# A change to a kernel

A Trainium2 kernel in Tile. Each change is traced through the code before it is run; then its result is given, and at the end why.

## The inputs

From the reference program:

~~~python
D_MODEL = 1024
BATCH = 1
SEQ = 2048
DEPTH = 1
GRID_W = 64
CTX_LEN = 256
N_MIXERS = 4
N_MOD = 6
EPS = 1e-6
FFN_HIDDEN = -(-8 * D_MODEL // (3 * 256)) * 256
GLA_HEADS = 4
GLA_QK = D_MODEL // 2
GLA_VD = D_MODEL
GLA_DK = GLA_QK // GLA_HEADS
GLA_DV = GLA_VD // GLA_HEADS
GLA_RANK = 16
GLA_GATE_NORM = 16.0
GLA_CHUNK = 64
GLA_IN = 2 * GLA_QK + GLA_VD + D_MODEL + 2 * GLA_RANK
HY_SHORT = 3
HY_BANDS = 16
HY_EMB = 1 + 2 * HY_BANDS
HY_FILTER_DIM = 64
HY_DECAY_TARGET = 1e-2
HY_FAST_DECAY = 0.3
HY_SLOW_DECAY = 1.5
ML_HEADS = 4
ML_INNER = 2 * D_MODEL
ML_DH = ML_INNER // ML_HEADS
ML_BLOCK = 4
ML_NBLOCKS = ML_INNER // ML_BLOCK
ML_CONV = 3
ML_CHUNK = 64
S5_GROUP = 16
S5_GROUPS = D_MODEL // S5_GROUP
S5_STATE = 64
S5_DT_MIN = 1e-3
S5_DT_MAX = 1e-1
N_GLA = (DEPTH + 3) // N_MIXERS
N_HY = (DEPTH + 2) // N_MIXERS
N_ML = (DEPTH + 1) // N_MIXERS
N_S5 = DEPTH // N_MIXERS
kernel_name = 'hybrid_gla_hyena_mlstm_s5_trunk'
~~~

The reference program's inputs, by name, type and shape:

~~~text
x: float32 [1, 2048, 1024]
c: float32 [1, 1024]
ctx: float32 [1, 256, 1024]
c_ctx: float32 [1024]
mod_w: float32 [1, 1024, 6144]
mod_b: float32 [1, 6144]
norm_g: float32 [1, 4, 1024]
ffn_w_in: float32 [1, 1024, 5632]
ffn_w_out: float32 [1, 2816, 1024]
gla_w_in: float32 [1, 1024, 3104]
gla_w_gate: float32 [1, 2, 16, 512]
gla_b_gate: float32 [1, 2, 512]
gla_norm_g: float32 [1, 256]
gla_w_out: float32 [1, 1024, 1024]
hy_w_in: float32 [0, 1024, 3072]
hy_conv_w: float32 [0, 3, 3072]
hy_conv_b: float32 [0, 3072]
hy_f_w1: float32 [0, 33, 64]
hy_f_b1: float32 [0, 64]
hy_f_w2: float32 [0, 64, 64]
hy_f_b2: float32 [0, 64]
hy_f_w3: float32 [0, 64, 2048]
hy_f_freq: float32 [0, 64]
hy_f_bias: float32 [0, 1024]
hy_w_out: float32 [0, 1024, 1024]
ml_w_in: float32 [0, 1024, 4096]
ml_conv_w: float32 [0, 3, 2048]
ml_conv_b: float32 [0, 2048]
ml_w_q: float32 [0, 512, 4, 4]
ml_w_k: float32 [0, 512, 4, 4]
ml_w_v: float32 [0, 512, 4, 4]
ml_w_gates: float32 [0, 2, 6144, 8]
ml_b_gates: float32 [0, 2, 8]
ml_norm_g: float32 [0, 2048]
ml_skip: float32 [0, 2048]
ml_w_out: float32 [0, 2048, 1024]
s5_lam_re: float32 [0, 2, 64, 64]
s5_lam_im: float32 [0, 2, 64, 64]
s5_log_dt: float32 [0, 2, 64]
s5_b_re: float32 [0, 64, 64, 16]
s5_b_im: float32 [0, 64, 64, 16]
s5_c_re: float32 [0, 64, 16, 64]
s5_c_im: float32 [0, 64, 16, 64]
s5_d: float32 [0, 1024]
s5_w_glu: float32 [0, 1024, 2048]
~~~

## The kernel

This version passes the check below. Parts that the changes do not touch are left out, as marked.

~~~python
from contextlib import ExitStack
import concourse.bass as bass
from concourse import mybir
from concourse.masks import make_identity
from concourse._compat import with_exitstack
F32 = mybir.dt.float32
F32R = mybir.dt.float32r
I32 = mybir.dt.int32
AF = mybir.ActivationFunctionType
ALU = mybir.AluOpType
PSUM = bass.MemoryType.PSUM
DRAM = bass.MemoryType.DRAM
D = 1024
S = 2048
SC = 256
F = 2816
H = 4
DK = 128
DV = 256
EPS = 1e-6
KT = D // 128
GT = 512
NG = S // GT
NC_ = S // 128
FT = F // 128
NFP = FT // 2
P1, P2, P3, P4, P5, P6, P7 = range(7)
CHAIN = (P1, P2, P6, P7, P5, P4, P3)
@with_exitstack
def trunk(ctx, tc, x, cx, modw, cols, rows, consts, wqkr, wv, wvg, wgate, wout, w1, w2, out):
    nc = tc.nc
    sync = nc.sync
    st = nc.sync
    cst = ctx.enter_context(tc.tile_pool(name="cst", bufs=1))
    dram = ctx.enter_context(tc.tile_pool(name="dram", bufs=1, space=DRAM))
    q_d = [dram.tile([H, 128, GT], F32, name=f"q_d{g}") for g in range(NG)]
    k_d = [dram.tile([H, 128, GT], F32, name=f"k_d{g}") for g in range(NG + 1)]
    v_d = [dram.tile([4, 128, D], F32, name=f"v_d{g}") for g in range(NG + 1)]
    r_d = [dram.tile([KT, 128, GT], F32, name=f"r_d{g}") for g in range(NG)]
    T_d = [[dram.tile([4, 128, GT], F32, name=f"T_d{p}{i}") for i in range(7)] for p in range(2)]
    S_d = [[dram.tile([NFP, 128, GT], F32, name=f"S_d{p}{i}") for i in range(7)] for p in range(2)]
    W_d = [dram.tile([NFP, 128, 512], F32, name=f"W_d{i}") for i in range(7)]
    l1_d = [dram.tile([128, D], F32, name=f"l1_d{c}") for c in range(NC_)]
    op_d = [dram.tile([128, D], F32, name=f"op_d{c}") for c in range(NC_)]
    ub_d = [dram.tile([128, D], F32, name=f"ub_d{c}") for c in range(NC_)]
    qb_d = [dram.tile([128, H, 128], F32, name=f"qb_d{c}") for c in range(NC_)]
    ident = cst.tile([128, 128], F32, name="ident")
    make_identity(nc, ident)
    col = cst.tile([128, 100], F32, name="col")
    sync.dma_start(out=col, in_=cols)
    ones = cst.tile([128, 128], F32, name="ones")
    nc.gpsimd.memset(ones, 1.0)
    nhalf = cst.tile([128, 4], F32, name="nhalf")
    nc.gpsimd.memset(nhalf, -0.5)
    mcol = cst.tile([128, 3, 3, KT], F32, name="mcol")
    A_d = [dram.tile([1, D], F32, name=f"A_d{j}") for j in range(2)]
    lnDb = cst.tile([128, NC_ + 2, H, 2], F32, name="lnDb")
    fb = cst.tile([128, NC_, H], F32, name="fb")
    pT = ExitStack()
    tbp = pT.enter_context(tc.tile_pool(name="tbp", bufs=1))
    Tb = tbp.tile([128, H, DV], F32, name="Tb")
    def split(src, hi, lo, e_hi="act"):
        if e_hi == "act":
            nc.scalar.copy(out=hi, in_=src)
        else:
            nc.vector.tensor_copy(out=hi, in_=src)
        nc.vector.tensor_sub(out=lo, in0=src, in1=hi.bitcast(F32))
    def rstd_of(pool, ss, n, width, tag):
        m = pool.tile([128, n], F32, name="m" + tag, tag="m" + tag, bufs=3)
        nc.gpsimd.tensor_scalar(out=m, in0=ss, scalar1=1.0 / width, scalar2=EPS, op0=ALU.mult, op1=ALU.add)
        rs = pool.tile([128, n], F32, name="r" + tag, tag="r" + tag, bufs=3)
        nc.gpsimd.tensor_tensor(out=rs, in0=m, in1=nhalf[:, 0:n], op=ALU.pow)
        return rs
    def mm3(ps, ahi, alo, bhi, blo, start, stop):
        nc.tensor.matmul(out=ps, lhsT=ahi, rhs=bhi, start=start, stop=False)
        nc.tensor.matmul(out=ps, lhsT=ahi, rhs=blo, start=False, stop=False)
        nc.tensor.matmul(out=ps, lhsT=alo, rhs=bhi, start=False, stop=stop)
    def norm_tile(pool, src, rtag):
        junk = pool.tile([128, D], F32, name="xh", tag="xh", bufs=4)
        ss = pool.tile([128, 1], F32, name="ss", tag="ss", bufs=3)
        nc.scalar.activation(out=junk, in_=src, func=AF.Square, accum_out=ss)
        rs = rstd_of(pool, ss, 1, float(D), rtag)
        nc.vector.tensor_scalar_mul(out=junk, in0=src, scalar1=rs[:, 0:1])
        return junk
    def transp_mod(psp, ptag, nb, xhs, k, dst, sc, sh):
        n = len(xhs)
        tp = psp.tile([128, 512], F32, name="tp", tag=ptag, bufs=nb)
        for t in range(n):
            nc.tensor.transpose(out=tp[:, 128 * t:128 * t + 128], in_=xhs[t][:, 128 * k:128 * k + 128], identity=ident)
        nc.scalar.activation(out=dst, in_=tp[:, 0:128 * n], func=AF.Identity, scale=sc, bias=sh)
    p1 = ExitStack()
    p1t = ExitStack()
    hk = p1t.enter_context(tc.tile_pool(name="hk", bufs=2, side="right"))
    wp = p1t.enter_context(tc.tile_pool(name="wp", bufs=2, side="right"))
    c1 = p1.enter_context(tc.tile_pool(name="c1", bufs=1))
    hp = p1.enter_context(tc.tile_pool(name="hp", bufs=2))
    def norm_rows(src, nt):
        xhs = []
        for t in range(nt):
            xt = hp.tile([128, D], F32, name="xt", tag="xt", bufs=2)
            sync.dma_start(out=xt, in_=src[128 * t:128 * t + 128, :])
            xhs.append(norm_tile(hp, xt, "a"))
        return xhs
    silu = cst.tile([128, 2, KT], F32, name="silu")
# ... lines 105 to 111 left out
    with tc.tile_pool(name="pro", bufs=1) as pro, tc.tile_pool(name="prop", bufs=1, space=PSUM) as prop:
        pm = [prop.tile([128, 512], F32, name=f"pm{n}") for n in range(3)]
        macc = [pro.tile([128, 512], F32, name=f"macc{a}") for a in range(2)]
        for k in range(KT):
            mw = pro.tile([128, 2048], F32, name="mw", tag="mw", bufs=4)
# ... lines 117 to 129 left out
        mrow = pro.tile([2, 1536], F32, name="mrow")
        for n in range(3):
            nc.scalar.copy(out=mrow[:, 512 * n:512 * n + 512], in_=pm[n][0:2, :])
        pmc = prop.tile([128, 16, 2], F32, name="pmc")
        pmd = prop.tile([128, 2, 4, 2], F32, name="pmd")
# ... lines 135 to 145 left out
    gp = p1.enter_context(tc.tile_pool(name="gp", bufs=1, reuse_waits="tile"))
    ps1 = p1t.enter_context(tc.tile_pool(name="ps1", bufs=1, space=PSUM, reuse_waits="tile"))
    psg = p1.enter_context(tc.tile_pool(name="psg", bufs=1, space=PSUM, reuse_waits="tile", side="right"))
    mask = [c1.tile([128, 128], I32, name=f"mask{z}") for z in range(2)]
    rst = c1.tile([128, 4, 129], F32, name="rst")
    gcs = c1.tile([128, 4, 129], F32, name="gcs")
# ... lines 152 to 154 left out
    Tf = gp.tile([128, H, DV], F32, name="Tf")
    glt = [c1.tile([128, 128], F32R, name=f"glt{i}") for i in range(4)]
    for i in range(4):
        nc.vector.tensor_copy(out=glt[i][:, 96:128], in_=ones[:, 0:32])
    glrS = [c1.tile([128, GT], F32R, name=f"glrS{i}") for i in range(2)]
    wg = [c1.tile([128, 512], F32R, name=f"wg{z}") for z in range(2)]
    def load_consts():
        ctf = hp.tile([128, D], F32, name="ctf", tag="xt", bufs=2)
# ... lines 163 to 165 left out
        for z in range(2):
            t1 = hp.tile([128, D], F32, name="t1", tag="xt", bufs=2)
# ... lines 168 to 173 left out
    def make_h(xhs, nt, a):
        hi = [hk.tile([128, GT], F32R, name="hhi", tag="hhi", bufs=10) for k in range(KT)]
        lo = [hk.tile([128, GT], F32R, name="hlo", tag="hlo", bufs=10) for k in range(KT)]
        n = 128 * nt
        for k in range(KT):
            hf = hp.tile([128, GT], F32, name="hf", tag="hf", bufs=2)
            transp_mod(ps1, "tp", 2, xhs, k, hf[:, 0:n], mcol[:, a, 1, k:k + 1], mcol[:, a, 0, k:k + 1])
            split(hf[:, 0:n], hi[k][:, 0:n], lo[k][:, 0:n], "dve")
        return hi, lo
    def load_vg(src):
        w = wp.tile([128, 4, 288], F32, name="wfg", tag="wf", bufs=2)
        sync.dma_start(out=w, in_=src)
        hi = wp.tile([128, 4, 320], F32R, name="whig", tag="whi", bufs=3)
        lo = wp.tile([128, 4, 256], F32R, name="wlog", tag="wlo", bufs=3)
        nc.scalar.copy(out=hi[:, :, 0:288], in_=w)
        nc.vector.tensor_sub(out=lo, in0=w[:, :, 0:256], in1=hi[:, :, 0:256].bitcast(F32))
        nc.vector.tensor_sub(out=hi[:, :, 288:320], in0=w[:, :, 256:288], in1=hi[:, :, 256:288].bitcast(F32))
        return hi, lo
    def load_w(src, tag, wpool, width=1024):
        nb = 5 if tag else 3
        if wpool is wp:
            w = wpool.tile([128, 1152], F32, name="wf", tag="wf", bufs=2)[:, 0:width]
            sync.dma_start(out=w, in_=src)
            hi = wpool.tile([128, 1280], F32R, name="whi", tag="whi", bufs=3)[:, 0:width]
        else:
            w = wpool.tile([128, width], F32, name="wf" + tag, tag="wf" + tag, bufs=2)
            sync.dma_start(out=w, in_=src)
            hi = wpool.tile([128, width], F32R, name="whi" + tag, tag="whi" + tag, bufs=nb)
        lo = wpool.tile([128, width], F32R, name="wlo" + tag, tag="wlo" + tag, bufs=nb)
# ... lines 203 to 205 left out
    def evac(dst, src):
        ev[0] += 1
        if ev[0] % 2:
            nc.scalar.copy(out=dst, in_=src)
        else:
            nc.vector.tensor_copy(out=dst, in_=src)
    def col_proj(src, h, n, dst):
        whi, wlo = load_w(src, "", wp)
        ps = ps1.tile([128, 512], F32, name="pj", tag="pj", bufs=2)
        for k in range(KT):
            mm3(ps[:, 0:n], whi[:, 128 * k:128 * k + 128], wlo[:, 128 * k:128 * k + 128], h[0][k][:, 0:n], h[1][k][:, 0:n],
                k == 0, k == KT - 1)
        sb = hk.tile([128, GT], F32, name="stg", tag="stg", bufs=2)
        evac(sb[:, 0:n], ps[:, 0:n])
        st.dma_start(out=dst, in_=sb[:, 0:n])
    def proj_v(h, g, dq, tp, cache):
# ... lines 222 to 224 left out
        ps = ps1.tile([128, 2, 256], F32, name="pj", tag="pj", bufs=2)
# ... lines 226 to 232 left out
        sb = hk.tile([128, 2, 256], F32, name="stg", tag="stg", bufs=2)
# ... lines 234 to 240 left out
    def proj_vg(h, g, tp, cache):
# ... lines 242 to 245 left out
        sb = hk.tile([128, 2, 256], F32, name="stg", tag="stg", bufs=2)
        for t2 in range(2):
            t = 2 * tp + t2
            ps = ps1.tile([128, 512], F32, name="pj", tag="pj", bufs=2)
# ... lines 250 to 260 left out
            gs = hk.tile([128, 32], F32, name="gs", tag="gs", bufs=2)
# ... lines 262 to 267 left out
        def turn():
            tps = ps1.tile([128, 512], F32, name="tpg", tag="tp", bufs=2)
            for t2 in range(2):
                nc.tensor.transpose(out=tps[:, 128 * t2:128 * t2 + 128], in_=glt[2 * (tp % 2) + t2].bitcast(F32), identity=ident)
            nc.vector.tensor_copy(out=glrS[i][:, 256 * tp:256 * tp + 256], in_=tps[:, 0:256])
# ... lines 273 to 275 left out
    def gtile(shape, name):
        return psg.tile(shape, F32, name=name, tag="ga", bufs=4)
    def gates(g, cp, z):
# ... lines 279 to 282 left out
        gc = NC_ if g == NG else 4 * g + 2 * cp
        if z == 0:
            d["lnDf"] = gp.tile([128, 2, H, 2], F32, name="lnDf", tag="lnDf", bufs=3)
        flat = lambda t: t.rearrange("p n t -> p (n t)")
        cs = gp.tile([128, 2 * H, 129], F32, name=f"cs{z}", tag=f"cs{z}", bufs=2)
        for hh in range(2):
# ... lines 289 to 294 left out
            ab = gp.tile([128, 4, 128], F32, name="ab", tag="ab", bufs=2)
# ... lines 296 to 302 left out
        mid = gp.tile([128, 2 * H, 1], F32, name="mid", tag="mid", bufs=2)
# ... lines 304 to 311 left out
    def put_fb(gc, ln1):
        nc.vector.tensor_add(out=fb[:, gc, :], in0=ln1, in1=lnDb[:, gc, :, 0])
        x = nc.scalar.activation(out=fb[:, gc, :], in_=fb[:, gc, :], func=AF.Exp)
        last["exp"] = getattr(x, "ins", x)
    def gla_stages(g, i, c, first):
        is_ctx = g == NG
        gc = (NC_ + c) if is_ctx else 4 * g + c
        e = {}
        def s0():
            e["kc"] = gp.tile([128, H, 128], F32, name="kc", tag="kc", bufs=1)
            sync.dma_start(out=e["kc"], in_=k_d[g][:, :, 128 * c:128 * c + 128].rearrange("h p t -> p h t"))
            if not is_ctx:
                e["qc"] = gp.tile([128, H, 128], F32, name="qc", tag="qc", bufs=1)
                sync.dma_start(out=e["qc"], in_=q_d[g][:, :, 128 * c:128 * c + 128].rearrange("h p t -> p h t"))
            e["vc"] = gp.tile([128, D], F32, name="vc", tag="vc", bufs=1)
# ... lines 327 to 340 left out
        def s1():
            e["ks"], e["qs"] = [], []
            for z in range(2):
                eq = gp.tile([128, H, 128], F32, name="eq", tag="eq", bufs=2) if not is_ctx else None
                ek = gp.tile([128, H, 128], F32, name="ek", tag="ek", bufs=2)
# ... lines 346 to 357 left out
                if z == 0:
                    if prev["lnDf"] is not None:
                        fz = gp.tile([128, H], F32, name="fz", tag="fz", bufs=2)
# ... lines 361 to 368 left out
            e["vhi"] = gp.tile([128, D], F32R, name="vhi", tag="vhi", bufs=1)
            e["vlo"] = gp.tile([128, D], F32R, name="vlo", tag="vlo", bufs=1)
            split(e["vc"], e["vhi"], e["vlo"])
        def s2():
            e["pm"] = []
            if not is_ctx:
                for z in range(2):
# ... lines 376 to 378 left out
                    p = gp.tile([128, H, 128], F32, name=f"p{z}", tag="ab", bufs=2)
# ... lines 380 to 383 left out
            for z in range(2):
# ... lines 385 to 387 left out
                khi = gp.tile([128, H, 128], F32R, name="khi", tag="khi", bufs=2)
                klo = gp.tile([128, H, 128], F32R, name="klo", tag="klo", bufs=2)
                split(kt, khi, klo)
                e["kt"].append((khi, klo))
            if not is_ctx:
                nc.vector.tensor_add(out=e["pm"][0], in0=e["pm"][0], in1=e["pm"][1])
                e["phi"] = gp.tile([128, H, 128], F32R, name="phi", tag="phi", bufs=1)
                e["plo"] = gp.tile([128, H, 128], F32R, name="plo", tag="plo", bufs=1)
                split(e["pm"][0], e["phi"], e["plo"], "dve")
                e["ts"] = gp.tile([128, H, DV], F32, name="ts", tag="ts", bufs=1)
                for h in range(H):
                    nc.scalar.activation(out=e["ts"][:, h, :], in_=Tf[:, h, :], func=AF.Copy, scale=e["fz"][:, h:h + 1])
        def s3():
            vhi, vlo = e["vhi"], e["vlo"]
            for z in range(2):
                khi, klo = e["kt"][z]
                if z == 1 and gc == 0:
                    break
                if z == 1 and not (is_ctx and c == 0):
                    ub = gp.tile([128, H, DV], F32, name="ub", tag="ub", bufs=1)
                for hh in range(2):
                    U = gtile([128, 2, DV], "U")
                    for h2 in range(2):
                        h = 2 * hh + h2
                        vs = slice(DV * h, DV * h + DV)
                        mm3(U[:, h2, :], khi[:, h, :], klo[:, h, :], vhi[:, vs], vlo[:, vs], True, True)
                    hs = slice(2 * hh, 2 * hh + 2)
                    if z == 0:
                        if first:
                            nc.vector.tensor_copy(out=Tf[:, hs, :], in_=U)
                        elif not is_ctx:
                            nc.vector.tensor_add(out=Tf[:, hs, :], in0=e["ts"][:, hs, :], in1=U)
                        else:
                            for h2 in range(2):
                                h = 2 * hh + h2
                                nc.vector.scalar_tensor_tensor(out=Tf[:, h, :], in0=Tf[:, h, :], scalar=e["fz"][:, h:h + 1],
                                                               in1=U[:, h2, :], op0=ALU.mult, op1=ALU.add)
                    elif is_ctx and c == 0:
                        nc.scalar.copy(out=Tb[:, hs, :], in_=U)
                    elif is_ctx:
                        nc.scalar.copy(out=ub[:, hs, :], in_=U)
                    else:
                        for h2 in range(2):
                            h = 2 * hh + h2
                            nc.scalar.activation(out=ub[:, h, :], in_=U[:, h2, :], func=AF.Copy, scale=fb[:, gc - 1, h:h + 1])
                if z == 1:
                    if is_ctx and c == 1:
                        fx = gp.tile([128, H], F32, name="fx", tag="fx", bufs=1)
                        nc.vector.tensor_add(out=fx, in0=lnDb[:, NC_ + 1, :, 1], in1=lnDb[:, NC_, :, 0])
                        nc.scalar.activation(out=fx, in_=fx, func=AF.Exp)
                        for h in range(H):
                            nc.vector.scalar_tensor_tensor(out=Tb[:, h, :], in0=ub[:, h, :], scalar=fx[:, h:h + 1],
                                                           in1=Tb[:, h, :], op0=ALU.mult, op1=ALU.add)
                    elif not is_ctx:
                        st.dma_start(out=ub_d[gc], in_=ub.rearrange("p h v -> p (h v)"))
            if is_ctx:
                return
            osb = gp.tile([128, H, DV], F32, name="osb", tag="osb", bufs=1)
            for hh in range(2):
                o = gtile([128, 2, DV], "o")
                for h2 in range(2):
                    h = 2 * hh + h2
                    vs = slice(DV * h, DV * h + DV)
                    mm3(o[:, h2, :], e["phi"][:, h, :], e["plo"][:, h, :], vhi[:, vs], vlo[:, vs], True, False)
                    nc.tensor.matmul(out=o[:, h2, :], lhsT=e["qs"][0][:, h, :], rhs=e["ts"][:, h, :], start=False, stop=True)
                nc.scalar.copy(out=osb[:, 2 * hh:2 * hh + 2, :], in_=o)
            st.dma_start(out=op_d[gc], in_=osb.rearrange("p h v -> p (h v)"))
        return [s0, s1, s2, s3]
    def proj_units(g, h, n):
# ... lines 457 to 472 left out
        if g != NG:
            for j in range(KT):
                u.append(lambda j=j: col_proj(wqkr[8 + j], h, GT, r_d[g][j]))
        return u
    def mod_units():
# ... lines 478 to 480 left out
        def accum(sg, k0):
            if k0 == 0:
                st8[sg] = mp.tile([128, D], F32, name="acc", tag="acc", bufs=1)
            acc = st8[sg]
            for k in range(k0, k0 + 1):
                mw = mp.tile([128, D], F32, name="xt", tag="xt", bufs=2)
                sync.dma_start(out=mw, in_=modw[128 * k:128 * k + 128, D * sg:D * sg + D])
                if k == 0:
                    nc.vector.tensor_scalar_mul(out=acc, in0=mw, scalar1=silu[:, 0, 0:1])
                else:
                    nc.vector.scalar_tensor_tensor(out=acc, in0=mw, scalar=silu[:, 0, k:k + 1], in1=acc,
                                                   op0=ALU.mult, op1=ALU.add)
        def finish(sg):
            acc = st8[sg]
            if sg in (2, 5):
                j = 0 if sg == 2 else 1
                b1 = mp.tile([128, D], F32, name="xt", tag="xt", bufs=2)
                sync.dma_start(out=b1, in_=rows[2 * j:2 * j + 1, :].to_broadcast([128, D]))
                for n in range(2):
                    ps = ps1.tile([128, 512], F32, name="pj", tag="pj", bufs=2)
                    nc.tensor.matmul(out=ps, lhsT=ones, rhs=acc[:, 512 * n:512 * n + 512], start=True, stop=True)
                    nc.vector.tensor_add(out=b1[:, 512 * n:512 * n + 512], in0=ps, in1=b1[:, 512 * n:512 * n + 512])
                b2 = mp.tile([128, D], F32, name="xt", tag="xt", bufs=2)
# ... lines 504 to 506 left out
            else:
                ps = ps1.tile([128, KT, 2], F32, name="pj", tag="pj", bufs=2)
# ... lines 509 to 531 left out
    LAST_AT = 12
    mu = []
    for g in range(NG):
# ... lines 535 to 549 left out
        for i, u in enumerate(pu):
            u()
            if not is_last and i + 1 == nq:
                for c in range(4):
                    stages += gla_stages(g, g % 2, c, False)
            if i in extra:
                extra[i]()
            if mu and i >= 1:
                mu.pop(0)()
            if is_last:
                if i + 1 >= LAST_AT:
                    while stages:
                        stages.pop(0)()
                    for f in slots.get(i + 1 - LAST_AT, ()):
                        f()
                elif stages:
                    stages.pop(0)()
            else:
                wait -= 1
                if stages and wait <= 0:
                    ph = (len(stages) - 1) % 4
                    stages.pop(0)()
                    wait = gaps[3 - ph]
            if g == NG - 2 and i + 1 == len(pu):
                slots = {}
                for c in range(4):
                    for z, f in enumerate(gla_stages(g + 1, (g + 1) % 2, c, False)):
                        slots.setdefault(2 * c + z, []).append(f)
        if g + 1 < NG:
            hn[0] = make_h(xh_n, 4, 0)
    p1.close()
    last_exp = last["exp"]
    p2 = ExitStack()
    p2t = ExitStack()
    sp = p2.enter_context(tc.tile_pool(name="sp", bufs=2, reuse_waits="tile"))
    c2 = p2.enter_context(tc.tile_pool(name="c2", bufs=1, reuse_waits="tile"))
    ps2 = p2t.enter_context(tc.tile_pool(name="ps2", bufs=1, space=PSUM, reuse_waits="tile", side="right"))
    wo = {}
    def load_wo(ks, pool, spool):
        for k in ks:
            wo[k] = [pool.tile([128, D], F32R, name=f"wo_{n}{k}") for n in ("hi", "lo")]
        for k in ks:
            w = spool.tile([128, D], F32, name="wof", tag="xt2", bufs=2)
            sync.dma_start(out=w, in_=wout[128 * k:128 * k + 128, :])
            split(w, *wo[k])
    E = {}
    def back(gc):
        e = {}
        def rload(zs=(0, 1)):
            if "rt" not in e:
                e["rt"] = sp.tile([128, KT, 128], F32, name="rt", tag="rt", bufs=3)
            rt = e["rt"]
            src = r_d[gc // 4][:, :, 128 * (gc % 4):128 * (gc % 4) + 128].rearrange("k p t -> p k t")
            ks = slice(4 * zs[0], 4 * zs[-1] + 4)
            sync.dma_start(out=rt[:, ks, :], in_=src[:, ks, :])
            if len(zs) == 1:
                with tc.issue_after(last_exp):
                    nc.scalar.activation(out=rt[:, ks, :], in_=rt[:, ks, :], func=AF.Silu)
        def b0():
            if gc:
                ub = sp.tile([128, H, DV], F32, name="ub2", tag="ub2", bufs=2)
                sync.dma_start(out=ub.rearrange("p h v -> p (h v)"), in_=ub_d[gc])
            qb = sp.tile([128, H, 128], F32, name="qb2", tag="qb2", bufs=3)
            sync.dma_start(out=qb, in_=qb_d[gc])
            op = sp.tile([128, H, DV], F32, name="op2", tag="op2", bufs=3)
            sync.dma_start(out=op.rearrange("p h v -> p (h v)"), in_=op_d[gc])
# ... lines 616 to 618 left out
            if gc == NC_ - 1:
                E[0] = sp.tile([128, H, DV], F32, name="E", tag="E", bufs=3)
                for h in range(H):
                    nc.scalar.activation(out=E[0][:, h, :], in_=Tb[:, h, :], func=AF.Copy, scale=fb[:, gc, h:h + 1])
            e["q"], e["s"] = qb, E[0]
            if gc:
                nxt = sp.tile([128, H, DV], F32, name="E", tag="E", bufs=3)
# ... lines 626 to 629 left out
        def b1():
            op = e["op"]
            ss = sp.tile([128, H], F32, name="ssh", tag="ssh", bufs=3)
            on = sp.tile([128, H, DV], F32, name="on", tag="on", bufs=2)
            for hh in range(2):
                o = ps2.tile([128, 2, DV], F32, name="o2", tag="pa", bufs=4)
# ... lines 636 to 640 left out
                for h2 in range(2):
                    h = 2 * hh + h2
                    nc.scalar.activation(out=on[:, h, :], in_=op[:, h, :], func=AF.Square, accum_out=ss[:, h:h + 1])
            rs = rstd_of(sp, ss, H, float(DV), "h")
            for h in range(H):
                nc.vector.tensor_scalar_mul(out=on[:, h, :], in0=op[:, h, :], scalar1=rs[:, h:h + 1])
# ... lines 647 to 649 left out
        def mk_o():
            p = c2 if gc % 2 else c2b
            e["o"] = [p.tile([128, KT, 128], F32R, name=n, tag=n, bufs=1) for n in ("ohi", "olo")]
        def b2(zs=(0, 1)):
            on, rt = e["on"], e["rt"]
            if "o" not in e:
                mk_o()
            ohi, olo = e["o"]
            for kh in zs:
                ks = slice(4 * kh, 4 * kh + 4)
                tp = ps2.tile([128, 4, 128], F32, name="tp2", tag="pa", bufs=4)
# ... lines 661 to 668 left out
        def b3(n):
            ohi, olo = e["o"]
            if n == 0:
                e["y"] = sq.tile([128, D], F32, name="y2", tag="y2", bufs=2)
                e["ss2"] = sq.tile([128, 2], F32, name="ss2", tag="ss2", bufs=2)
                e["py"] = []
            ns = slice(512 * n, 512 * n + 512)
            py = ps2y.tile([128, 512], F32, name="py", tag="py", bufs=4)
            for k in range(KT):
                mm3(py, ohi[:, k, :], olo[:, k, :], wo[k][0][:, ns], wo[k][1][:, ns], k == 0, k == KT - 1)
            nc.scalar.activation(out=e["y"][:, ns], in_=py, func=AF.Square, accum_out=e["ss2"][:, n:n + 1])
            e["py"].append(py)
        def b4(xhs):
            y, ss2, pys = e["y"], e["ss2"], e["py"]
            xt = sq.tile([128, D], F32, name="xt2", tag="xt2", bufs=2)
            sync.dma_start(out=xt, in_=x[128 * gc:128 * gc + 128, :])
            sst = sq.tile([128, 1], F32, name="sst", tag="sst", bufs=2)
# ... lines 686 to 691 left out
            (nc.vector if gc == 0 else nc.gpsimd).tensor_tensor(out=y, in0=y, in1=xt, op=ALU.add)
            st.dma_start(out=l1_d[gc], in_=y)
            xhs.append(norm_tile(sq, y, "b"))
        return [b0, b1, b2, b3, b4, rload]
    def h2_units(g, xhs):
        p, n1 = divmod(g, 2)
        Td = T_d[p]
        def hmod(k):
            hf = sq.tile([128, GT], F32, name="hf2", tag="hf2", bufs=4)
            transp_mod(ps2, "pa", 4, xhs, k, hf, mcol[:, 2, 1, k:k + 1], mcol[:, 2, 0, k:k + 1])
            return hf
        def first(k):
            st.dma_start(out=Td[P1 if k < 4 else P2][k % 4], in_=hmod(k))
        def second(k):
            eng = nc.gpsimd if g else nc.vector
            bl = sq.tile([128, D], F32, name="bl", tag="xt2", bufs=2)
            b11, b21 = bl[:, 0:GT], bl[:, GT:D]
            sync.dma_start(out=b11, in_=Td[P1][k])
            sync.dma_start(out=b21, in_=Td[P2][k])
            b12, b22 = hmod(k), hmod(k + 4)
            st.dma_start(out=Td[P3][k], in_=b22)
            def comb(i, out, x, y):
                eng.tensor_tensor(out=out, in0=x, in1=y, op=ALU.subtract)
                st.dma_start(out=Td[i][k], in_=out)
            comb(P5, b11, b12, b11)
            comb(P7, b12, b22, b12)
            t2 = sq.tile([128, GT], F32, name="t2", tag="hf2", bufs=4)
            comb(P6, t2, b22, b11)
            comb(P4, b21, b21, t2)
        if n1:
            return [lambda k=k: first(k) for k in range(KT)]
        return [lambda k=k: second(k) for k in range(4)]
    order = list(range(NC_ - 1, -1, -1))
# ... lines 725 to 741 left out
    bk[2][0]()
    p1t.close()
    sq = p2t.enter_context(tc.tile_pool(name="sq", bufs=2, reuse_waits="tile", side="right"))
    c2b = p2.enter_context(tc.tile_pool(name="c2b", bufs=1, reuse_waits="tile", side="right"))
    ps2y = p2.enter_context(tc.tile_pool(name="ps2y", bufs=1, space=PSUM, reuse_waits="tile"))
    load_wo(range(4, KT), c2b, sq)
    A2 = sq.tile([128, D], F32, name="A2", tag="A2", bufs=1)
    sync.dma_start(out=A2, in_=A_d[0].to_broadcast([128, D]))
    bk[0][2]((1,))
    pend = []
    xhs = {g: [] for g in range(NG)}
    for i, gc in enumerate(order):
# ... lines 754 to 761 left out
        for _ in range(3 if gc // 4 % 2 == 0 else 2):
            if pend:
                pend.pop(0)()
        bk[i][4](xhs[gc // 4])
        if gc % 4 == 0:
            pend += h2_units(gc // 4, xhs[gc // 4][::-1])
    p2.close()
    pT.close()
    p3 = ExitStack()
    hL = p3.enter_context(tc.tile_pool(name="hL", bufs=1, reuse_waits="tile"))
    w3 = p3.enter_context(tc.tile_pool(name="w3", bufs=2, reuse_waits="tile"))
    o3 = p3.enter_context(tc.tile_pool(name="o3", bufs=2, reuse_waits="tile"))
    ps3 = p3.enter_context(tc.tile_pool(name="ps3", bufs=1, space=PSUM, reuse_waits="tile"))
    for u in pend:
        u()
    p2t.close()
    hR = p3.enter_context(tc.tile_pool(name="hR", bufs=1, reuse_waits="tile", side="right"))
    ps3z = p3.enter_context(tc.tile_pool(name="ps3z", bufs=1, space=PSUM, reuse_waits="tile", side="right"))
    T = {}
    def load_T(p, i):
        pool = hL if i in (P1, P2, P6) else hR
        t = pool.tile([128, 4, 2, GT], F32R, name=f"T{i}", tag=f"T{i}", bufs=1)
        for k in range(4):
            raw = t[:, k, 1, :].bitcast(F32)
            sync.dma_start(out=raw, in_=T_d[p][i][k])
            nc.scalar.copy(out=t[:, k, 0, :], in_=raw)
            nc.vector.tensor_sub(out=t[:, k, 1, :], in0=raw, in1=t[:, k, 0, :].bitcast(F32))
        T[i] = t
    def w2_units():
        hold = {}
        def wl(fp, half, n):
            t = o3.tile([128, 512], F32, name="wl", tag="wl", bufs=3)
            sync.dma_start(out=t, in_=w2[fp + NFP * half, :, 512 * n:512 * n + 512])
            return t
        def sub(i, fp, x, y, op=ALU.subtract):
            nc.vector.tensor_tensor(out=x, in0=x, in1=y, op=op)
            st.dma_start(out=W_d[i][fp], in_=x)
            return x
        def t1(fp):
            sub(P5, fp, wl(fp, 0, 1), wl(fp, 0, 0))
        def t3(fp):
            b12 = wl(fp, 0, 1)
            b22 = wl(fp, 1, 1)
            hold[0] = sub(P7, fp, b22, b12)
        def t2(fp):
            b11 = wl(fp, 0, 0)
            hold[0] = sub(P6, fp, b11, hold[0], ALU.add)
        def t4(fp):
            sub(P4, fp, wl(fp, 1, 0), hold[0])
        return [lambda fp=fp, t=t: t(fp) for fp in range(NFP) for t in (t1, t3, t2, t4)]
    units = w2_units()
    class Feat:
        def __init__(self, p, f):
            self.p, self.f = p, f
            self.wg = w3.tile([128, 1024], F32, name="wg", tag="wg", bufs=2)
            sync.dma_start(out=self.wg, in_=w1[2 * f])
            self.u = [w3.tile([128, 512], F32, name=f"wu{j}", tag=f"wu{j}", bufs=3) for j in range(2)]
            for j in range(2):
                sync.dma_start(out=self.u[j], in_=w1[2 * f + 1, :, 512 * j:512 * j + 512])
        def block(self, i):
            a11, a12 = self.wg[:, 0:512], self.wg[:, 512:1024]
            a21, a22 = self.u
            if i == P1:
                return a11
            if i == P2:
                return a12
            if i == P4:
                return a22
            if i == P6:
                self.s3 = w3.tile([128, 512], F32, name="s3", tag="s3", bufs=1)
                nc.vector.tensor_sub(out=self.s3, in0=a11, in1=a21)
                nc.vector.tensor_add(out=a21, in0=a21, in1=a22)
                self.s2 = w3.tile([128, 512], F32, name="s2", tag="s2", bufs=2)
# ... lines 835 to 841 left out
        def product(self, i):
            src = self.block(i)
            w = w3.tile([128, 2, 512], F32R, name="whl", tag="whl", bufs=8)
            nc.scalar.copy(out=w[:, 0, :], in_=src)
            nc.vector.tensor_sub(out=w[:, 1, :], in0=src, in1=w[:, 0, :].bitcast(F32))
            if i == P6:
                nc.vector.tensor_sub(out=self.s2, in0=self.wg[:, 512:1024], in1=self.s2)
            if i == P1:
                self.X = ps3.tile([128, GT], F32, name="X", tag="X", bufs=3)
                ps, first = self.X, True
            elif i == P2:
                ps, first = ps3.tile([128, GT], F32, name="Y", tag="Y", bufs=1), True
            elif i == P7:
                self.Z = ps3z.tile([128, GT], F32, name="Z", tag="Z", bufs=2)
                ps, first = self.Z, True
            else:
                ps, first = (self.Z if i == P4 else self.X), False
            t = T[i]
            for k in range(4):
                ks = slice(128 * k, 128 * k + 128)
                for n, (a, b) in enumerate(((0, 0), (0, 1), (1, 0))):
                    nc.tensor.matmul(out=ps, lhsT=w[:, a, ks], rhs=t[:, k, b, :], start=first and k == 0 and n == 0,
                                     stop=k == 3 and n == 2, skip_group_check=True)
            if i == P1:
                self.g0 = o3.tile([128, GT], F32, name="g0", tag="g0", bufs=2)
                nc.scalar.copy(out=self.g0, in_=ps)
            elif i == P2:
                nc.vector.tensor_add(out=self.g0, in0=self.g0, in1=ps)
                nc.scalar.activation(out=self.g0, in_=self.g0, func=AF.Silu)
            elif i == P6:
                self.a0 = o3.tile([128, GT], F32, name="a0", tag="a0", bufs=4)
                nc.scalar.copy(out=self.a0, in_=ps)
            elif i == P7:
                self.a1 = o3.tile([128, GT], F32, name="a1", tag="a1", bufs=4)
                nc.scalar.copy(out=self.a1, in_=ps)
            elif i == P5:
                nc.vector.tensor_add(out=self.a1, in0=self.a1, in1=ps)
            elif i == P4:
                nc.vector.tensor_add(out=self.a0, in0=self.a0, in1=ps)
                nc.vector.tensor_mul(out=self.a0, in0=self.a0, in1=self.g0)
                self.store(P1 if self.f < NFP else P2, self.a0)
            else:
                g1 = o3.tile([128, GT], F32, name="g1", tag="g1", bufs=1)
                nc.scalar.activation(out=g1, in_=ps, func=AF.Silu)
                nc.vector.tensor_mul(out=self.a1, in0=self.a1, in1=g1)
                if self.f >= NFP:
                    self.store(P4, self.a1)
        def store(self, i, t):
            st.dma_start(out=S_d[self.p][i][self.f % NFP], in_=t)
        def combine(self, lo):
            def comb(i, x, y, op):
                t = o3.tile([128, GT], F32, name="sa", tag="sa", bufs=3)
                nc.vector.tensor_tensor(out=t, in0=x, in1=y, op=op)
                self.store(i, t)
                return t
            comb(P7, lo.a0, lo.a1, ALU.subtract)
            s1 = comb(P5, lo.a1, self.a1, ALU.add)
            s2 = comb(P6, s1, lo.a0, ALU.subtract)
            comb(P3, self.a0, s2, ALU.subtract)
    seq = [(p, f) for p in (1, 0) for fp in range(NFP) for f in (fp, fp + NFP)]
    feats = {}
    for i in CHAIN:
        load_T(1, i)
    n = len(seq)
    for t in range(n + 1):
        if t < n:
            feats[t] = Feat(*seq[t])
        for lag, i in ((0, P1), (1, P5), (0, P2), (1, P4), (0, P6), (1, P3), (0, P7)):
            j = t - lag
            if not 0 <= j < n:
                continue
            feats[j].product(i)
            if j == n // 2 - 1:
                load_T(0, i)
        if units:
            units.pop(0)()
        if t >= 2 and t % 2 == 0:
            feats[t - 1].combine(feats[t - 2])
    p3.close()
    p4 = ExitStack()
    r4 = p4.enter_context(tc.tile_pool(name="r4", bufs=1, reuse_waits="tile"))
    y4 = p4.enter_context(tc.tile_pool(name="y4", bufs=1, reuse_waits="tile"))
    ps4 = p4.enter_context(tc.tile_pool(name="ps4", bufs=1, space=PSUM, reuse_waits="tile"))
    A5 = y4.tile([128, D], F32, name="A5")
    sync.dma_start(out=A5, in_=A_d[1].to_broadcast([128, D]))
    def ring(tag, src):
        t = r4.tile([128, 2, 512], F32R, name=tag, tag=tag, bufs=14)
        raw = t[:, 1, :].bitcast(F32)
        sync.dma_start(out=raw, in_=src)
        nc.scalar.copy(out=t[:, 0, :], in_=raw)
        nc.vector.tensor_sub(out=t[:, 1, :], in0=raw, in1=t[:, 0, :].bitcast(F32))
        return t
    def w2_block(i, fp):
        if i not in (P1, P2, P3):
            return ring("wr", W_d[i][fp])
        half, nn = {P1: (0, 0), P2: (1, 0), P3: (1, 1)}[i]
        raw = r4.tile([128, 512], F32, name="wraw", tag="wraw", bufs=4)
        sync.dma_start(out=raw, in_=w2[fp + NFP * half, :, 512 * nn:512 * nn + 512])
        t = r4.tile([128, 2, 512], F32R, name="wr", tag="wr", bufs=14)
        nc.scalar.copy(out=t[:, 0, :], in_=raw)
        nc.vector.tensor_sub(out=t[:, 1, :], in0=raw, in1=t[:, 0, :].bitcast(F32))
        return t
    def square(y, h, ss, src):
        junk = y4.tile([128, 512], F32, name="junk", tag="junk", bufs=2)
        nc.scalar.activation(out=junk, in_=src, func=AF.Square, accum_out=ss[:, h:h + 1])
    def scale5(y, h, src):
        hs = slice(512 * h, 512 * h + 512)
        nc.vector.tensor_mul(out=y[:, hs], in0=src, in1=A5[:, hs])
    def finish(y, ss, gc):
        l1 = y4.tile([128, D], F32, name="l14", tag="l14", bufs=2)
        sync.dma_start(out=l1, in_=l1_d[gc])
        nc.gpsimd.tensor_tensor(out=ss[:, 2:3], in0=ss[:, 0:1], in1=ss[:, 1:2], op=ALU.add)
        rs = rstd_of(y4, ss[:, 2:3], 1, float(D), "z")
        nc.vector.scalar_tensor_tensor(out=y, in0=y, scalar=rs[:, 0:1], in1=l1, op0=ALU.mult, op1=ALU.add)
        st.dma_start(out=out[128 * gc:128 * gc + 128, :], in_=y)
    def out_group(p, tx, tw, last):
        lo, hi = slice(0, 512), slice(512, 1024)
        X = [ps4.tile([128, 512], F32, name="X4", tag=tx, bufs=4) for j in range(4)]
        y0 = [y4.tile([128, D], F32, name="y0", tag="y0", bufs=6) for j in range(4)]
        y1 = [y4.tile([128, D], F32, name="y1", tag="y1", bufs=4) for j in range(4)]
        s0 = [y4.tile([128, 3], F32, name="s0", tag="s0", bufs=8) for j in range(4)]
        s1 = [y4.tile([128, 3], F32, name="s1", tag="s1", bufs=8) for j in range(4)]
        W = None
        for i in CHAIN:
            if i in (P2, P7):
                W = [ps4.tile([128, 512], F32, name="W4", tag=tw, bufs=4) for j in range(4)]
            po = W if i in (P2, P7, P4) else X
            first = i in (P1, P2, P7)
            def mm(j, fp, a, w):
                for n, (x, z) in enumerate(((0, 0), (0, 1), (1, 0))):
                    nc.tensor.matmul(out=po[j], lhsT=a[:, x, 128 * j:128 * j + 128], rhs=w[:, z, :],
                                     start=first and fp == 0 and n == 0, stop=fp == NFP - 1 and n == 2, skip_group_check=True)
            def post(j):
                ps = po[j]
                if i == P1:
                    nc.scalar.copy(out=y0[j][:, lo], in_=ps)
                elif i == P2:
                    nc.vector.tensor_add(out=y0[j][:, lo], in0=y0[j][:, lo], in1=ps)
                    square(y0[j], 0, s0[j], y0[j][:, lo])
                    scale5(y0[j], 0, y0[j][:, lo])
                elif i == P6:
                    nc.scalar.copy(out=y1[j][:, lo], in_=ps)
                elif i == P7:
                    nc.scalar.copy(out=y1[j][:, hi], in_=ps)
                elif i == P5:
                    nc.vector.tensor_add(out=y1[j][:, hi], in0=y1[j][:, hi], in1=ps)
                    square(y1[j], 1, s1[j], y1[j][:, hi])
                    scale5(y1[j], 1, y1[j][:, hi])
                elif i == P4:
                    nc.vector.tensor_add(out=y1[j][:, lo], in0=y1[j][:, lo], in1=ps)
                    square(y1[j], 0, s1[j], y1[j][:, lo])
                    scale5(y1[j], 0, y1[j][:, lo])
                    finish(y1[j], s1[j], 4 * (2 * p) + j)
                else:
                    square(y0[j], 1, s0[j], ps)
                    scale5(y0[j], 1, ps)
                    finish(y0[j], s0[j], 4 * (2 * p + 1) + j)
            if last and i == P3:
                aw = [(ring("ar", S_d[p][i][fp]), w2_block(i, fp)) for fp in range(NFP)]
                for j in range(4):
                    for fp in range(NFP):
                        mm(j, fp, *aw[fp])
                    post(j)
            else:
                for fp in range(NFP):
                    a, w = ring("ar", S_d[p][i][fp]), w2_block(i, fp)
                    for j in range(4):
                        mm(j, fp, a, w)
                        if fp == NFP - 1:
                            post(j)
# ... lines 1012 to 1014 left out
_ORDER = ["x", "cx", "modw", "cols", "rows", "consts", "wqkr", "wv", "wvg", "wgate", "wout", "w1", "w2"]
# ... lines 1016 to 1039 left out
    def colp(m):
        n = m.shape[1] // 128
        return m.reshape(8, 128, n, 128).transpose(2, 1, 0, 3).reshape(n, 128, 1024)
# ... lines 1043 to 1059 left out
def kernel(**inputs):
# ... lines 1061 to 1067 left out
    args = [nc.dram_tensor(n, arrays[n].shape, mybir.dt.from_np(arrays[n].dtype), kind="ExternalInput").ap()
            for n in _ORDER]
    args.append(nc.dram_tensor("out_0_dram", (S, D), F32, kind="ExternalOutput").ap())
# ... lines 1071 to 1075 left out
~~~

## The check

Each version is built for the chip and then run in the instruction-level simulator with its race detector on. The run must end, and the outputs must be finite and agree with the reference within bounds. A version can fail by a data race, a semaphore race, a deadlock, NaN or inf, wrong values, a read of memory that it has not written, or a refusal by the build. The simulator fills memory that was never written with NaN and refuses most reads of bytes that still belong to an earlier tile. Tile gives a tile its slot at its first write; tiles of one tag take their slots in the order in which the code first writes them, while other ready work may be reordered; a deadlock over slots is found when the kernel is built.

## Change 1, to the kernel above

~~~diff
--- before.py
+++ after.py
@@ -44,6 +44,7 @@
     op_d = [dram.tile([128, D], F32, name=f"op_d{c}") for c in range(NC_)]
     ub_d = [dram.tile([128, D], F32, name=f"ub_d{c}") for c in range(NC_)]
     qb_d = [dram.tile([128, H, 128], F32, name=f"qb_d{c}") for c in range(NC_)]
+    Tb_d = dram.tile([128, D], F32, name="Tb_d")
     ident = cst.tile([128, 128], F32, name="ident")
     make_identity(nc, ident)
     col = cst.tile([128, 100], F32, name="col")
@@ -56,9 +57,6 @@
     A_d = [dram.tile([1, D], F32, name=f"A_d{j}") for j in range(2)]
     lnDb = cst.tile([128, NC_ + 2, H, 2], F32, name="lnDb")
     fb = cst.tile([128, NC_, H], F32, name="fb")
-    pT = ExitStack()
-    tbp = pT.enter_context(tc.tile_pool(name="tbp", bufs=1))
-    Tb = tbp.tile([128, H, DV], F32, name="Tb")
     def split(src, hi, lo, e_hi="act"):
         if e_hi == "act":
             nc.scalar.copy(out=hi, in_=src)
@@ -153,6 +151,7 @@
     nc.gpsimd.memset(rst[:, :, 0:1], 0.0)
     nc.gpsimd.memset(gcs[:, :, 0:1], 0.0)
     Tf = gp.tile([128, H, DV], F32, name="Tf")
+    Tb = gp.tile([128, H, DV], F32, name="Tb")
     glt = [c1.tile([128, 128], F32R, name=f"glt{i}") for i in range(4)]
     for i in range(4):
         nc.vector.tensor_copy(out=glt[i][:, 96:128], in_=ones[:, 0:32])
@@ -438,6 +437,7 @@
                         for h in range(H):
                             nc.vector.scalar_tensor_tensor(out=Tb[:, h, :], in0=ub[:, h, :], scalar=fx[:, h:h + 1],
                                                            in1=Tb[:, h, :], op0=ALU.mult, op1=ALU.add)
+                        st.dma_start(out=Tb_d, in_=Tb.rearrange("p h v -> p (h v)"))
                     elif not is_ctx:
                         st.dma_start(out=ub_d[gc], in_=ub.rearrange("p h v -> p (h v)"))
             if is_ctx:
@@ -581,6 +581,8 @@
     last_exp = last["exp"]
     p2 = ExitStack()
     p2t = ExitStack()
+    p3 = ExitStack()
+    hG = p3.enter_context(tc.tile_pool(name="hG", bufs=1, reuse_waits="tile"))
     sp = p2.enter_context(tc.tile_pool(name="sp", bufs=2, reuse_waits="tile"))
     c2 = p2.enter_context(tc.tile_pool(name="c2", bufs=1, reuse_waits="tile"))
     ps2 = p2t.enter_context(tc.tile_pool(name="ps2", bufs=1, space=PSUM, reuse_waits="tile", side="right"))
@@ -609,7 +611,7 @@
             if gc:
                 ub = sp.tile([128, H, DV], F32, name="ub2", tag="ub2", bufs=2)
                 sync.dma_start(out=ub.rearrange("p h v -> p (h v)"), in_=ub_d[gc])
-            qb = sp.tile([128, H, 128], F32, name="qb2", tag="qb2", bufs=3)
+            qb = sp.tile([128, H, 128], F32, name="qb2", tag="qb2", bufs=2)
             sync.dma_start(out=qb, in_=qb_d[gc])
             op = sp.tile([128, H, DV], F32, name="op2", tag="op2", bufs=3)
             sync.dma_start(out=op.rearrange("p h v -> p (h v)"), in_=op_d[gc])
@@ -617,6 +619,8 @@
             if gc < NC_ - 2:
                 rload()
             if gc == NC_ - 1:
+                Tb = sp.tile([128, H, DV], F32, name="ub2", tag="ub2", bufs=2)
+                sync.dma_start(out=Tb.rearrange("p h v -> p (h v)"), in_=Tb_d)
                 E[0] = sp.tile([128, H, DV], F32, name="E", tag="E", bufs=3)
                 for h in range(H):
                     nc.scalar.activation(out=E[0][:, h, :], in_=Tb[:, h, :], func=AF.Copy, scale=fb[:, gc, h:h + 1])
@@ -721,6 +725,15 @@
         if n1:
             return [lambda k=k: first(k) for k in range(KT)]
         return [lambda k=k: second(k) for k in range(4)]
+    T, T_pool = {}, {P1: hG}
+    def load_T(p, i):
+        t = T_pool[i].tile([128, 4, 2, GT], F32R, name=f"T{i}", tag=f"T{i}", bufs=1)
+        for k in range(4):
+            raw = t[:, k, 1, :].bitcast(F32)
+            sync.dma_start(out=raw, in_=T_d[p][i][k])
+            nc.scalar.copy(out=t[:, k, 0, :], in_=raw)
+            nc.vector.tensor_sub(out=t[:, k, 1, :], in0=raw, in1=t[:, k, 0, :].bitcast(F32))
+        T[i] = t
     order = list(range(NC_ - 1, -1, -1))
     bk = [back(gc) for gc in order]
     with tc.issue_after(last_exp):
@@ -765,28 +778,14 @@
         bk[i][4](xhs[gc // 4])
         if gc % 4 == 0:
             pend += h2_units(gc // 4, xhs[gc // 4][::-1])
+        if gc == 3:
+            load_T(1, P1)
     p2.close()
-    pT.close()
-    p3 = ExitStack()
+    w3 = p3.enter_context(tc.tile_pool(name="w3", bufs=2, reuse_waits="tile"))
     hL = p3.enter_context(tc.tile_pool(name="hL", bufs=1, reuse_waits="tile"))
-    w3 = p3.enter_context(tc.tile_pool(name="w3", bufs=2, reuse_waits="tile"))
     o3 = p3.enter_context(tc.tile_pool(name="o3", bufs=2, reuse_waits="tile"))
     ps3 = p3.enter_context(tc.tile_pool(name="ps3", bufs=1, space=PSUM, reuse_waits="tile"))
-    for u in pend:
-        u()
-    p2t.close()
-    hR = p3.enter_context(tc.tile_pool(name="hR", bufs=1, reuse_waits="tile", side="right"))
-    ps3z = p3.enter_context(tc.tile_pool(name="ps3z", bufs=1, space=PSUM, reuse_waits="tile", side="right"))
-    T = {}
-    def load_T(p, i):
-        pool = hL if i in (P1, P2, P6) else hR
-        t = pool.tile([128, 4, 2, GT], F32R, name=f"T{i}", tag=f"T{i}", bufs=1)
-        for k in range(4):
-            raw = t[:, k, 1, :].bitcast(F32)
-            sync.dma_start(out=raw, in_=T_d[p][i][k])
-            nc.scalar.copy(out=t[:, k, 0, :], in_=raw)
-            nc.vector.tensor_sub(out=t[:, k, 1, :], in0=raw, in1=t[:, k, 0, :].bitcast(F32))
-        T[i] = t
+    T_pool.update({i: hL for i in (P2, P6, P7)})
     def w2_units():
         hold = {}
         def wl(fp, half, n):
@@ -899,33 +898,61 @@
             s2 = comb(P6, s1, lo.a0, ALU.subtract)
             comb(P3, self.a0, s2, ALU.subtract)
     seq = [(p, f) for p in (1, 0) for fp in range(NFP) for f in (fp, fp + NFP)]
-    feats = {}
-    for i in CHAIN:
+    n = len(seq)
+    feats = {0: Feat(*seq[0]), 1: Feat(*seq[1])}
+    load_T(1, P2)
+    for j, i in ((0, P1), (1, P1), (0, P2)):
+        feats[j].product(i)
+    load_T(1, P6)
+    feats[1].product(P2)
+    load_T(1, P7)
+    pend.pop(0)()
+    feats[0].product(P6)
+    for u in pend:
+        u()
+    p2t.close()
+    hR = p3.enter_context(tc.tile_pool(name="hR", bufs=1, reuse_waits="tile", side="right"))
+    ps3z = p3.enter_context(tc.tile_pool(name="ps3z", bufs=1, space=PSUM, reuse_waits="tile", side="right"))
+    T_pool.update({i: hR for i in (P3, P4, P5)})
+    for i in (P5, P4, P3):
         load_T(1, i)
-    n = len(seq)
-    for t in range(n + 1):
+    for j, i in ((0, P7), (1, P6), (1, P7), (0, P5), (0, P4), (0, P3)):
+        feats[j].product(i)
+    for _ in range(2):
+        units.pop(0)()
+    for t in range(2, n + 1):
         if t < n:
             feats[t] = Feat(*seq[t])
         for lag, i in ((0, P1), (1, P5), (0, P2), (1, P4), (0, P6), (1, P3), (0, P7)):
             j = t - lag
-            if not 0 <= j < n:
+            if not j < n:
                 continue
             feats[j].product(i)
             if j == n // 2 - 1:
                 load_T(0, i)
         if units:
             units.pop(0)()
-        if t >= 2 and t % 2 == 0:
+        if t % 2 == 0:
             feats[t - 1].combine(feats[t - 2])
     p3.close()
     p4 = ExitStack()
-    r4 = p4.enter_context(tc.tile_pool(name="r4", bufs=1, reuse_waits="tile"))
+    rA = p4.enter_context(tc.tile_pool(name="rA", bufs=1, reuse_waits="tile"))
     y4 = p4.enter_context(tc.tile_pool(name="y4", bufs=1, reuse_waits="tile"))
-    ps4 = p4.enter_context(tc.tile_pool(name="ps4", bufs=1, space=PSUM, reuse_waits="tile"))
+    rB = p4.enter_context(tc.tile_pool(name="rB", bufs=1, reuse_waits="tile"))
+    rC = p4.enter_context(tc.tile_pool(name="rC", bufs=1, reuse_waits="tile"))
+    ps4 = {"W": p4.enter_context(tc.tile_pool(name="ps4", bufs=1, space=PSUM, reuse_waits="tile")),
+           "X": p4.enter_context(tc.tile_pool(name="ps4x", bufs=1, space=PSUM, reuse_waits="tile", side="right"))}
+    count = {"ar": 0, "wr": 0}
+    def slot(tag):
+        i = count[tag] % 14
+        count[tag] += 1
+        first, nf = {"ar": (rA, 4), "wr": (rB, 10)}[tag]
+        pool, sfx, nb = (first, "", nf) if i < nf else (rC, "2", 14 - nf)
+        return pool.tile([128, 2, 512], F32R, name=tag, tag=tag + sfx, bufs=nb)
     A5 = y4.tile([128, D], F32, name="A5")
     sync.dma_start(out=A5, in_=A_d[1].to_broadcast([128, D]))
     def ring(tag, src):
-        t = r4.tile([128, 2, 512], F32R, name=tag, tag=tag, bufs=14)
+        t = slot(tag)
         raw = t[:, 1, :].bitcast(F32)
         sync.dma_start(out=raw, in_=src)
         nc.scalar.copy(out=t[:, 0, :], in_=raw)
@@ -935,9 +962,9 @@
         if i not in (P1, P2, P3):
             return ring("wr", W_d[i][fp])
         half, nn = {P1: (0, 0), P2: (1, 0), P3: (1, 1)}[i]
-        raw = r4.tile([128, 512], F32, name="wraw", tag="wraw", bufs=4)
+        raw = rB.tile([128, 512], F32, name="wraw", tag="wraw", bufs=4)
         sync.dma_start(out=raw, in_=w2[fp + NFP * half, :, 512 * nn:512 * nn + 512])
-        t = r4.tile([128, 2, 512], F32R, name="wr", tag="wr", bufs=14)
+        t = slot("wr")
         nc.scalar.copy(out=t[:, 0, :], in_=raw)
         nc.vector.tensor_sub(out=t[:, 1, :], in0=raw, in1=t[:, 0, :].bitcast(F32))
         return t
@@ -956,7 +983,7 @@
         st.dma_start(out=out[128 * gc:128 * gc + 128, :], in_=y)
     def out_group(p, tx, tw, last):
         lo, hi = slice(0, 512), slice(512, 1024)
-        X = [ps4.tile([128, 512], F32, name="X4", tag=tx, bufs=4) for j in range(4)]
+        X = [ps4[tx].tile([128, 512], F32, name="X4", tag=tx, bufs=4) for j in range(4)]
         y0 = [y4.tile([128, D], F32, name="y0", tag="y0", bufs=6) for j in range(4)]
         y1 = [y4.tile([128, D], F32, name="y1", tag="y1", bufs=4) for j in range(4)]
         s0 = [y4.tile([128, 3], F32, name="s0", tag="s0", bufs=8) for j in range(4)]
@@ -964,7 +991,7 @@
         W = None
         for i in CHAIN:
             if i in (P2, P7):
-                W = [ps4.tile([128, 512], F32, name="W4", tag=tw, bufs=4) for j in range(4)]
+                W = [ps4[tw].tile([128, 512], F32, name="W4", tag=tw, bufs=4) for j in range(4)]
             po = W if i in (P2, P7, P4) else X
             first = i in (P1, P2, P7)
             def mm(j, fp, a, w):
~~~

### Trace

1. The hunks in diff order.
 - New DRAM tile `Tb_d` [128, 1024].
 - Pools `pT`/`tbp` go away, and `Tb` becomes a tile of `gp`.
 - In `s3`, ctx chunk 1 stores `Tb` to `Tb_d`.
 - `p3` and a left pool `hG` open before `sp`.
 - Tag `qb2` drops from 3 to 2 buffers.
 - `b0` of chunk 15 reloads `Tb` into tag `ub2`.
 - `load_T` is defined earlier, over `T_pool`.
 - `load_T(1, P1)` runs at gc 3.
 - `w3` opens before `hL`; T7 moves from `hR` to `hL`.
 - The first two features are written out by hand; the loop starts at t = 2.
 - Phase 4: `r4` becomes `rA`/`rB`/`rC` with `slot`; `ps4` splits into left "W" and right "X".

2. Is `Tb` in `gp` written before it is read? Ctx chunk 0 does `nc.scalar.copy(out=Tb[:, hs, :], in_=U)` for both halves. Chunk 1 then updates each head, and `st.dma_start(out=Tb_d, ...)` follows the four updates. DRAM [128, 1024] matches the rearranged [128, 4*256]. `b0` at gc 15 executes `sync.dma_start(out=Tb.rearrange(...), in_=Tb_d)`. Both ends are tiles, so the DMA pair gets its completion wait. `gp` closes with `p1`, after the store is recorded.

3. The assignment makes `Tb` local to `b0`. Its printed reads sit inside `if gc == NC_ - 1`, after the tile is made. Lines 626 to 629 are left out. Chunk 15 takes two `ub2` tiles, `ub` then `Tb`, which exactly fills two slots. `Tb` is read only by the four activations into `E[0]`, so chunk 14's `ub` can follow without a cycle.

4. Does `qb2` with 2 buffers lock? `qb` is written in `b0`; its read lies in left-out lines of `b1`. The recurrence state travels with it: `e["s"]` lives from `b0` to `b1`, and each `b0` but chunk 0's also writes `nxt`. With `b0` of n, n+1 and n+2 issued and `b1` of n not, four `E` tiles would be live against `bufs=3`. The passing version therefore already holds at most two outstanding, assuming `s` is read in `b1`. A later `b0` waiting for a `qb2` slot waits for matmuls that need only earlier loads. No cycle shows, though the loop order in 754 to 761 is left out.

5. Space in phase 2, bytes per partition.
 - cst 2656.
 - `hG`: 4*2*512*4 = 16384.
 - `sp`: rt 12288, ub2 8192, qb2 4096, op2 12288, E 12288, on 8192, small tiles about 288: 57632. If the first `load_wo` staged through `sp`, add 8192: 65824.
 - `c2` 40960 without any staging for `load_wo`, and `c2b` 40960 (four `wo` pairs and one `o` pair each).
 - `sq`: y2 8192, xt2 8192, hf2 8192, xh 16384, A2 4096, small about 608: 45664.

 Sum: 2656 + 16384 + 65824 + 40960 + 40960 + 45664 = 212448. The Trainium skill's SBUF page leaves about 208 KiB. It fits by about 400 at the worst assumption and by 8192 more without the staging. Left-out small tiles could nibble at it. The lowered `qb2` suits such a budget.

6. Early phase 2, with `hk` and `wp` still open: `hk` 2*20480 + 4096 + 256 = 45312; `wp` 9216 + 15360 + 12288 = 36864. With cst, `hG`, `sp`, `c2`: 2656 + 16384 + 65824 + 40960 + 82176 = 208000, below about 212,800.

7. Phase 3 before `p2t.close()`: `w3` = wg 8192 + wu 12288 + s3 2048 + s2 4096 + whl 32768 = 59392; `hL` 49152; `o3` 34816. With cst and `hG`: 162400; plus `sq` 45664 = 208064. After `hR` (49152) replaces `sq`: 211552, the same T total as before. Both fit.

8. Pool order. Left: cst, `hG`, `sp`, `c2`; `p2.close()` pops down to `hG`, then `w3`, `hL`, `o3` stack on it. Right: `sq`, `c2b`; `c2b` leaves with `p2`, `sq` with `p2t`, then `hR`. PSUM: `ps2` has 4 right banks while `ps3` has X 3 + Y 1 = 4 left; then `ps3z` takes 2. No overlap.

9. Does `T_d[1][P1]` hold data at gc 3? Group 3 queues eight `first` units at gc 12; gc 11 to 8 pop three each, so all eight run. Group 2's four `second` units run during gc 7 and 6, two per trip. So every `T_d[1]` block is recorded before gc 3. For `T_d[0]`, group 1's eight run by gc 1, and group 0's four run in `pend.pop(0)()` plus the following loop, before any `load_T(0, ...)`.

10. Feature order. Feature 0: P1, P2, P6, P7, P5, P4, P3. Feature 1: P1, P2, P6, P7, then at t = 2 P5, P4, P3. X must see P1, P6, P5, P3 and Z P7, P4: held. Each product has its T: P2, P6 and P7 are loaded ahead of their products; P5, P4, P3 after `hR` opens.

11. Is `s3`, `bufs=1`, overwritten too soon? Feature 1's P6 now comes before feature 0's P5, which was not so earlier. Lines 835 to 841 are left out. The printed algebra makes `s3` = a11 - a21 the P7 operand, and P5's operand the sum placed in a21. Feature 0's P7 precedes feature 1's P6, so the slot is free. `s2` has two buffers for features 0 and 1; feature 0's P3 precedes feature 2's P6.

12. Other rings at t = 2: X 3 slots; Z 2, feature 0's finished after P4; Y 1, read by DVE before feature 1 reuses it; g0 2; a0 and a1 4, for features 0 to 3. A middle trip t = 22: feature 21's P1 was issued at t = 21 and reloaded there; its P5 reload follows at t = 22. At t = 44 only lag 1 runs, and `combine` joins 43 with 42. Units: 2 + 43 pops cover 44.

13. Could PE lock at `pend.pop(0)()`? Its transposes need `pa` banks and `xh` tiles, and depend on no later product. `hR` waits for `sq` readers already queued.

14. `slot`: for ar, indices 0 to 3 use `rA`, 4 to 13 `rC`; for wr, 0 to 9 `rB`, 10 to 13 `rC`. Each subring returns after 14 calls, as a 14-ring does. The last P3 holds 11 pairs, never above 4 or 10 in a subring. PSUM: 4 left, 4 right. The calls in 1012 to 1014 are left out, so keys "X" and "W" cannot be confirmed.

15. Weighing. No fault was followed to failure. The tightest points are the phase 2 space (about 400 bytes on the worst assumption) and the reordered `s3`, closed by feature 0's P7 standing before feature 1's P6. The riskiest new access is the early `load_T(1, P1)` into `hG`, closed by the unit counts of step 9 and `hG` lying apart from `sp`. The forecast is a pass, with a space refusal as the main residue.

Verdict before the run: it passes the check (chance of passing: 83 in 100).

### Result

The version passed the check. It also gave the right result on a Trainium2 chip.

## Why change 1 passed

A near version produced NaN or inf:

~~~text
NonfiniteError: W_d3_109 has 65536 nan elements, 100%
~~~

From that version to this one:

~~~diff
--- before.py
+++ after.py
@@ -919,4 +919,6 @@
     for j, i in ((0, P7), (1, P6), (1, P7), (0, P5), (0, P4), (0, P3)):
         feats[j].product(i)
+    for _ in range(2):
+        units.pop(0)()
     for t in range(2, n + 1):
         if t < n:
~~~

The change starts the feature loop at `t = 2`, so the `w2_units()` list loses two of the trips that drained it. `units` holds 4 calls for each of `NFP` = 11 blocks, 44 in all. Before the change, `range(n + 1)` with n = 44 gave 45 trips, enough for 44 pops. `range(2, n + 1)` gives 43.

The lines `for _ in range(2): units.pop(0)()` restore two pops, and 2 + 43 = 45 covers 44; `if units:` absorbs the spare one.

The near version lacks exactly those two lines. One unit is never issued: the last in the order (t1, t3, t2, t4), `t4(10)`, whose `sub(P4, ...)` is the only writer of `W_d[P4][10]`. P4 is 3, and the message names `W_d3_109` with 65536 NaN elements, which is one 128 x 512 block, 100% NaN. Phase 4 reads that block through `ring("wr", W_d[i][fp])`.

The deciding rule comes from the code: each DRAM block needs its one writer issued. The NaN fill of unwritten memory is the check's stated rule. On a chip the near version would multiply whatever bytes lay there; that is not run.

The trace in hindsight. The forecast was right. Step 12 decided it with "Units: 2 + 43 pops cover 44", which recounts correctly, though it did not say which block one missing unit would leave unwritten. Step 15 named the early `load_T(1, P1)` as the riskiest access, closed by the `h2_units` counts of step 9, and left the `w2_units()` pop count out. Step 4 (loop order in `back`'s use), step 5 (which pool stages the first `load_wo`), step 11 (`block`'s left-out operands) and step 14 (the `out_group` keys) rested partly on left-out lines. The pass settles that the space fits, that no slot deadlock arises from `qb2` or `s3`, and that the keys into `ps4` are valid.

To carry over. When a loop's first trips are peeled off or its range is shortened, count every side list that the loop drains one item per trip against the new number of trips, and name the buffer whose only writer is the last item.
